# A change to a kernel

A Trainium2 kernel in raw Bass. Each change is traced through the code before it is run; then its result is given, and at the end why.

## The inputs

From the reference program:

~~~python
D_MODEL = 2048
BATCH = 1
SEQ = 256
DEPTH = 1
N_META = 16
BLOCK = 128
PAD = BLOCK - N_META
MIX_W = D_MODEL
GROUP_W = MIX_W // 4
SSM_W = GROUP_W
SSM_H = 16
SSM_G = SSM_W // SSM_H
SSM_P = 64
ML_HEADS = 4
ML_DH = GROUP_W // ML_HEADS
ML_CONV = 4
FX_HEADS = 4
FX_DH = GROUP_W // FX_HEADS
POOL_WINDOWS = (2, 4, 8, 16)
POOL_GW = GROUP_W // len(POOL_WINDOWS)
D_FF = 4 * D_MODEL
EPS = 1e-6
NEG = -1e30
IN_SPLIT = (SSM_W, GROUP_W, GROUP_W, GROUP_W, GROUP_W, ML_HEADS, ML_HEADS, GROUP_W, GROUP_W, GROUP_W, FX_HEADS, GROUP_W)
IN_COLS = sum(IN_SPLIT)
F32 = jnp.float32
_first_inputs = first_inputs
_narrow_inputs = first_inputs
DEPTH_2 = 2
MLA_HEADS = 8
MLA_NOPE_DIM = 128
MLA_ROPE_DIM = 64
MLA_V_DIM = 128
Q_LORA_RANK = 512
KV_LORA_RANK = 256
MLA_WIDTH = MLA_HEADS * MLA_V_DIM
RET_HEADS = 8
RET_QK_DIM = 128
RET_V_DIM = 128
RET_WIDTH = RET_HEADS * RET_V_DIM
RET_CHUNK = 128
MIX_WIDTH = MLA_WIDTH + RET_WIDTH
D_FF_2 = 4 * D_MODEL
Q_BLOCK = 128
def setup_inputs(seed=0):
    out = dict(first_inputs(seed))
    for name, value in second_inputs(seed + 1).items():
        if name != "x":
            out[name + "_2"] = value
    return out
def setup_inputs(seed=0):
    import zlib
    import numpy as np
    out = dict(_drawn_inputs(seed))
    spreads = {}
    factors = {'attn_norm_2': 8.0,
     'q_norm_2': 8.0,
     'kv_norm_2': 8.0,
     'w_uq_2': 4.157,
     'beta_attn_2': 64.0,
     'beta_ret_2': 8.0,
     'mlp_norm_2': 8.0,
     'final_norm_2': 7.726}
    for name, (base, spread) in spreads.items():
        noise = np.random.default_rng([zlib.crc32(name.encode()), seed]).standard_normal(out[name].shape)
        drawn = base * np.exp(spread * noise) if base else spread * noise
        out[name] = __import__('jax').numpy.asarray(drawn.astype(out[name].dtype))
    for name, factor in factors.items():
        out[name] = (out[name] * factor).astype(out[name].dtype)
    return out
~~~

## The kernel

This version passes the check below. Parts that the changes do not touch are left out, as marked.

~~~python
import math
from contextlib import ExitStack
import numpy as np
import concourse.bass as bass
from concourse import mybir
F32 = mybir.dt.float32
F32R = mybir.dt.float32r
I32 = mybir.dt.int32
ALU = mybir.AluOpType
ACT = mybir.ActivationFunctionType
AX = mybir.AxisListType
P = 128
D = 2048
KD = D // P
CHUNKS = D // 512
SEQ = 256
RT = SEQ // P
META = 16
L = META + SEQ
FF = 4 * D
EPS = 1e-6
# ... lines 22 to 28 left out
DH = 128
TAPS = 4
SSM_G, SSM_H, SSM_P = 32, 16, 64
ST = SSM_G * SSM_P // P
# ... lines 33 to 37 left out
W_IN2 = 4928
C_Q, C_KV, C_KR, C_RQ, C_RK, C_RV, C_RG = 0, 512, 768, 832, 1856, 2880, 3904
HEADS2 = 8
DN, DR = 128, 64
# ... lines 42 to 45 left out
V_PRE_MIX, V_PRE_FFN, V_LAM_RE, V_LAM_IM, V_LOG_DT, V_D, V_GLU_B, V_CONV, V_ML_G, V_POOL = (
    0, 16, 32, 48, 64, 80, 84, 92, 124, 128)
V_LAYER, V_PER_LAYER = 132, 54
V_ATTN, V_QN, V_KVN, V_BETA, V_MLP = 0, 16, 20, 22, 38
# ... lines 50 to 53 left out
def constants():
# ... lines 55 to 63 left out
    parts = dict(
        ident=np.eye(P),
        eps=np.full((P, 1), EPS),
# ... lines 67 to 73 left out
    at, place = 0, {}
# ... lines 75 to 78 left out
NORM = dict(ss=1, rsr=1, tr=8, trhi=8, xt=8)
STAGES = dict(
    first_norm=dict(ss=1, rsr=1, xn=2, tr=KD, trhi=KD, xt=KD), w_in1=dict(quad=10, tile=18, evA=36),
    w_out=dict(quad=5, half=1), post=dict(sq=RT, ssum=RT, ss=RT, mo0=CHUNKS, resid0=CHUNKS, resid=CHUNKS),
    pre_ffn=NORM, up=dict(quad=16, tile=48, uph=64, upd=64), down=dict(quad=16, sth=64, stl=64, half=1),
    col=dict(col=1), pre_attn=NORM, w_in2a=dict(quad=4, evA=4, evD=4, half=1),
# ... lines 85 to 92 stand in the diff
             5: (COL_MQ, T_MQ), 6: (COL_MQ + 512, T_MK), 7: (COL_PU, T_PU), 8: (COL_MQ + 1024, T_MV),
             9: (COL_MQ + 1536, T_MO)}
LAST = 9
def tiles_before(q):
    return 0 if q == 0 else 4 * (q - 1)
MIX_PANELS = [("mix", 0), ("glu", 0), ("glu", 1), ("mix", 1), ("glu", 2), ("glu", 3)] + [("mix", i) for i in range(2, 16)]
MIX_ORDER = (4, 5, 6, 7, 0, 1, 2, 3)
def mix_bank(r, n):
    return 4 * (n // 2) + 2 * r + n % 2
# ... lines 102 to 107 stand in the diff
class Steps:
    def __init__(self):
        self.n = {k: 0 for stage in STAGES.values() for k in stage}
        self.per_layer = {k: sum(STAGES[s].get(k, 0) for s in LAYER) for k in self.n}
        self.layer = None
    def stage(self, name):
        at = {}
        for k, steps in STAGES[name].items():
            n = self.n[k]
            at[k] = n if self.layer is None else self.layer * self.per_layer[k] + n
            self.n[k] = n + steps
        return at
    def peek(self, name):
        n = dict(self.n)
        at = self.stage(name)
        self.n = n
        return at
# ... lines 125 to 131 left out
def build(nc, A, out, place, n_const):
    with ExitStack() as ctx:
# ... lines 134 to 136 left out
        whi = sb("whi", [P, 2, 2048], F32R)
        wlo = sb("wlo", [P, 2, 2048], F32R)
        xT_at = -(-nc.sbuf_base // 32) * 32
        xT1 = sb("xT", [P, KD, 2, L], F32R)
        xT = xT1[:, :, :, :].rearrange("p k s t -> p (k s t)")[:, 0:KD * 2 * SEQ].rearrange(
            "p (k n) -> p k n", k=KD)
        under = nc.alloc_sbuf_tensor_at("under_xT", [P, KD * 2 * L], F32, offset=xT_at)
        stage_at = -(-nc.sbuf_base // 32) * 32
        stage = sb("stage", [P, 4, 2 * SEQ], F32R)
# ... lines 146 to 148 left out
        small = sb("small", [P, 2048])
        cst = sb("cst", [P, n_const])
        cols = sb("cols", [P, V_ALL])
        lcol = sb("lcol", [P, V_PER_LAYER])
        ss = sb("ss", [P, 24])
        ss_parts = ss[:, 16:24]
        rs = sb("rs", [P, 16])
        R_ATTN, R_Q, R_KV, R_MLA, R_FFN, R_POST = 0, 2, 4, 6, 8, 10
        ps = ctx.enter_context(nc.psum_tensor("ps", [P, 8, 512], F32))
        def const(name, rows=P):
            at, n = place[name]
            return cst[0:rows, at:at + n]
        ident = const("ident")
        eps = const("eps")
        select = const("select", HEADS1).rearrange("p (h n) -> p h n", h=HEADS1)
        def carve(mem, at, *shape):
            n = int(np.prod(shape))
            v = mem[:, at:at + n]
            if len(shape) == 2:
                return v.rearrange("p (a b) -> p a b", a=shape[0])
            if len(shape) == 3:
                return v.rearrange("p (a b c) -> p a b c", a=shape[0], b=shape[1])
            return v
        hT = carve(big, 0, FF // P, SEQ)
        pT = carve(big, 0, 36, L)
        WORK = 36 * L
# ... lines 175 to 179 left out
        zb = carve(big, WORK + 1024, 2, ST, 32)
# ... lines 181 to 203 left out
        FINE, COARSE = 16, L // 16
# ... lines 205 to 214 left out
        proj = carve(big, 0, RT, W_IN2)
        qn = carve(big, RT * W_IN2, RT, HEADS2, DN + DR)
        HW = RT * W_IN2 + RT * 1536
        qkT = carve(big, HW, 2, 512)
        soft = carve(big, HW + 1024, 2, 384)
        prob = carve(big, HW + 1792, 2, 384)
        probT = carve(big, HW + 2560, 2, 384)
        kv = carve(under, 4608, RT, HEADS2, 256)
        qrT = carve(small, 0, 2, SEQ)
        krT = carve(small, 512, SEQ)
# ... lines 225 to 230 stand in the diff
        pos_f = sb("pos_f", [P, RT])
        tq1, tq2 = carve(small, 1408, 8, 32), carve(small, 1664, 8, 32)
        up_lo = sb("up_lo", [P, 2, SEQ])
# ... lines 234 to 236 left out
        names = ["raw0", "raw1", "raw2", "raw3", "rawg0", "rawg1", "rawg2", "rawg3",
                 "ar", "bct", "bt", "bu", "bur", "col", "cols", "cpy", "ct", "cv1", "cv2", "dS", "em", "evA",
                 "evD", "evT", "fe", "fin", "fl", "fmix", "fn", "fp", "fsc", "ft", "fv", "fx", "g1", "g2",
                 "g3", "g4", "g5", "gel", "gn", "gsh", "gst", "hi", "hn", "ld_cst", "ld_dt", "dtr", "ld_gain", "ld_gb",
# ... lines 241 to 248 stand in the diff
            return ps[0:rows, bank, at:at + n]
        @block.sync
        def _(sp):
            st = Steps()
            def quad(Q, src, view, first=False):
                for u in range(4):
                    if not first:
                        sp.wait_ge(sig["lo"], 4 * Q + u - 3)
                    sp.dma_start(view(raw[:, u, :]), src(u)).then_inc(sig[f"raw{u}"], 16)
            def plain(width):
                return lambda slot: slot[:, 0:width]
            def tiled(k, width):
                return lambda slot: slot[:, 0:k * width].rearrange("p (k n) -> p k n", k=k)
# ... lines 262 to 265 left out
            def square(w, rows0, c0):
                return w[rows0:rows0 + 512, c0].rearrange("(k p) n -> p k n", p=P)
# ... lines 268 to 337 left out
            with sp.Fori(0, DEPTH2) as layer:
# ... lines 339 to 349 left out
                quad(st.stage("w_uq")["quad"], lambda u: w[u * P:u * P + P, :], plain(1536))
                w = of("w_ukv_2")
                quad(st.stage("w_ukv")["quad"], lambda u: w[(u % 2) * P:(u % 2) * P + P,
# ... lines 353 to 361 stand in the diff
                    st.stage(name)
                st.leave()
            for i in range(2 * RT):
                r, c = i // 2, slice(i % 2 * (D // 2), i % 2 * (D // 2) + D // 2)
                sp.wait_ge(sig["fin"], i + 1)
                sp.dma_start(out[0, r * P:(r + 1) * P, c], mo[:, r, c]).then_inc(sig["st_out"], 16)
            sp.wait_ge(sig["st_out"], 16 * 2 * RT)
        @block.tensor
        def _(pe):
            st = Steps()
            mm, tr = pe.matmul, pe.transpose
            def panel_rows(s, chunks, x_of, start, stop, at=0, bank_of=lambda r, n: 4 * r + n, free=None, half=False):
                for r in range(RT):
                    for part, w in ((0, whi), (0, wlo), (1, whi)):
                        for n, (c0, width) in enumerate(chunks):
                            bank = bank_of(r, n)
# ... lines 378 to 384 left out
            def xT_of(k):
                return lambda part, r: xT[:, k, part * SEQ + r * P:part * SEQ + (r + 1) * P]
            def need_panel(Q, u):
                pe.wait_ge(sig["lo"], 4 * Q + u + 1)
            def rows(name, ready=None, free=None, first=0, x_of=xT_of):
                at = st.stage(name)
                chunks = [(n * 512, 512) for n in range(4)]
                for k in range(KD):
                    need_panel(at["quad"], k)
                    if ready:
                        ready(k)
                    panel_rows(k % 2, chunks, x_of((first + k) % KD), k == 0, k == KD - 1, free=free if k == 0 else None,
                               half="half" in at and k == KD - 1).then_inc(sig["pan"], 1)
            def tile_banks(at, tile, ready):
                for b in range(KD // 2):
                    ready(b)
                    for j in range(2):
                        for r in range(RT):
                            last = tr(psum(b, P, at=SEQ * j + P * r), tile(2 * b + j, r), ident)
                    last.then_inc(sig["tr"], 1)
            def norm(name, resid):
                at = st.stage(name)
                tile_banks(at, lambda k, r: x[:, r, k * P:(k + 1) * P],
                           lambda b: pe.wait_ge(sig["resid"], resid["resid"] + b // 2 + 1))
                return at
            def tiles_left(at):
                return lambda r, n: pe.wait_ge(sig["xt"], at["xt"] + 4 * r + n + 1)
# ... lines 412 to 727 left out
            with pe.Fori(0, DEPTH2) as layer:
# ... lines 729 to 764 left out
                for k in range(4):
                    need_panel(at["quad"], k)
                    panel_rows(k % 2, [(0, 512), (512, 512), (1024, 512)],
                               lambda part, r: stage[:, k, part * SEQ + r * P:part * SEQ + (r + 1) * P],
                               k == 0, k == 3, bank_of=lambda r, n: Q_BANKS[r][n],
                               free=left_by_c if k == 0 else None, half=k == 3).then_inc(sig["pan"], 1)
                evq, at = at, st.stage("w_ukv")
                pe.wait_ge(sig["xt"], lora["xt"] + 3)
                def left_by_q(half):
                    def wait(r, n):
                        bank = 4 * r + 2 * half + n
# ... lines 776 to 778 left out
                for u in range(4):
                    half, k = divmod(u, 2)
                    need_panel(at["quad"], u)
                    panel_rows(u % 2, [(0, 512), (512, 512)], xT_of(k), k == 0, k == 1,
# ... lines 783 to 789 stand in the diff
                        pe.wait_ge(sig["evA"], evk["evA"] + 2)
                    if i == 8:
                        pe.wait_ge(sig["rope"], rope["rope"] + 2)
                    if i >= 2:
                        pe.wait_ge(sig["evT"], at["evT"] + (i if i >= 8 else i - 1))
# ... lines 795 to 810 left out
                def head_scores(i):
# ... lines 812 to 814 left out
                    if i >= 2:
                        pe.wait_ge(sig["dS"], at["dS"] + i - 1)
                    t = qkT[:, i % 2, :]
                    bank = 2 + i % 2
                    if i < 8:
                        mm(psum(bank, SEQ), t[:, SEQ:SEQ + P], t[:, 0:SEQ], start=True, stop=True)
                        last = mm(psum(bank, P, at=SEQ), t[:, SEQ + P:2 * SEQ], t[:, P:SEQ], start=True, stop=True)
                    else:
# ... lines 823 to 841 stand in the diff
                        v = [proj[:, r, C_RV + h * P:C_RV + (h + 1) * P] for r in range(RT)]
                    else:
# ... lines 844 to 856 stand in the diff
                    if 1 <= step < 17:
                        head_scores(step - 1)
                    if 2 <= step < 10:
                        head_values(step - 2)
                    if 11 <= step < 19:
# ... lines 862 to 877 stand in the diff
        @block.scalar
        def _(act):
            st = Steps()
            fn = act.activation
            def split(Q, u, width, used=True):
                act.wait_ge(sig[f"raw{u}"], 16 * (Q + 1))
                if used:
                    act.wait_ge(sig["pan"], 4 * Q + u - 1)
                act.copy(whi[:, u % 2, 0:width], raw[:, u, 0:width]).then_inc(sig["hi"], 1)
            def quad(Q, width, then={}, begun=0):
                for u in range(4):
                    if u >= begun:
                        split(Q, u, width)
                    if u + 1 in then:
                        then[u + 1]()
# ... lines 893 to 902 left out
            def norm_hi(at, gains, first=0, banks=range(KD // 2)):
                for b in banks:
                    act.wait_ge(sig["tr"], at["tr"] + b + 1)
                    for j in range(2):
                        k = (first + 2 * b + j) % KD
                        last = fn(xT[:, k, 0:SEQ], psum(b, SEQ, at=SEQ * j), ACT.Copy, scale=gains[:, k:k + 1])
                    last.then_inc(sig["trhi"], 1)
            def norm(name, gains, at_big, col):
                at = st.stage(name)
                def square(r):
                    fn(big[:, at_big + r * D:at_big + (r + 1) * D], x[:, r, :], ACT.Square,
                       accum_out=ss[:, col + r:col + r + 1])
                def scales():
                    square(1)
                    act.drain()
                    fn(rs[:, col:col + RT], ss[:, col:col + RT], ACT.Sqrt, scale=1.0 / D, bias=eps).then_inc(sig["ss"], 1)
                return at, square, {1: lambda: norm_hi(at, gains, banks=FIRST_BANKS),
                            2: lambda: (norm_hi(at, gains, banks=LAST_BANKS), square(0)), 3: scales}
# ... lines 921 to 924 left out
                Q, t0, u0 = at["quad"], at["tile"], at["upd"]
# ... lines 926 to 940 left out
            def down(last_tiles):
                at = st.stage("down")
                def four(i, between=None):
                    for u in range(4):
                        split(at["quad"] + i, u, D)
                        act.copy(stage[:, u, 0:SEQ], hT[:, bass.ds(i * 4 + u, 1), :].rearrange("p o n -> p (o n)"))\
                            .then_inc(sig["sth"], 1)
                        if u == 0 and between:
                            between()
                four(0, last_tiles)
                with act.Fori(1, STAGES["down"]["quad"]) as i:
                    four(i)
                return at
# ... lines 954 to 1181 left out
            with act.Fori(0, DEPTH2) as layer:
# ... lines 1183 to 1267 left out
                def decays(i):
                    if i >= 2:
                        act.wait_ge(sig["dS"], at["dS"] + i - 1)
                    fn(decay[:, i % 2, :], const("rel"), ACT.Exp, scale=LOG_GAMMA[i]).then_inc(sig["wr"], 1)
                def softmax(i):
                    m = i - 8
                    act.wait_ge(sig["nb"], at["nb"] + m + 1)
                    if m >= 2:
                        act.wait_ge(sig["xp"], at["xp"] + m - 1)
                    for r, (c0, c1) in enumerate(((0, P), (P, 384))):
# ... lines 1278 to 1324 stand in the diff
            fn(big[:, 4096:6144], x[:, 0, :], ACT.Square, accum_out=ss[:, 0:1])
            act.wait_ge(sig["resid"], st.n["resid"])
            fn(big[:, 6144:8192], x[:, 1, :], ACT.Square, accum_out=ss[:, 1:2])
            act.drain()
            fn(rs[:, 0:RT], ss[:, 0:RT], ACT.Sqrt, scale=1.0 / D, bias=eps).then_inc(sig["ss"], 1)
        @block.vector
        def _(dve):
            st = Steps()
            tt, ts, stt, copy = dve.tensor_tensor, dve.tensor_scalar, dve.scalar_tensor_tensor, dve.tensor_copy
            MUL, ADD, SUB = ALU.mult, ALU.add, ALU.subtract
            def split(Q, u, width):
                dve.wait_ge(sig["hi"], 4 * Q + u + 1)
                tt(wlo[:, u % 2, 0:width], raw[:, u, 0:width], whi[:, u % 2, 0:width].bitcast(F32), SUB).then_inc(sig["lo"], 1)
            def quad(Q, width, then={}, begun=0):
                for u in range(4):
                    if u >= begun:
                        split(Q, u, width)
                    if u + 1 in then:
                        then[u + 1]()
# ... lines 1344 to 1353 left out
            def norm_lo(at, gains, first=0, banks=range(KD // 2)):
                for b in banks:
                    dve.wait_ge(sig["trhi"], at["trhi"] + b + 1)
                    for j in range(2):
                        k = (first + 2 * b + j) % KD
                        last = stt(xT[:, k, SEQ:2 * SEQ], psum(b, SEQ, at=SEQ * j), gains[:, k:k + 1],
                                   xT[:, k, 0:SEQ].bitcast(F32), MUL, SUB)
                    last.then_inc(sig["xt"], 1)
# ... lines 1362 to 1414 left out
            def add_to_x(name, at, pan, scale=None):
                st.stage(name)
                for r in range(RT):
                    complete(r, at, pan)
                    for n in range(CHUNKS):
                        c = slice(n * 512, (n + 1) * 512)
                        if scale:
                            last = stt(x[:, r, c], psum(4 * r + n), scale(r), x[:, r, c], MUL, ADD)
                        else:
                            last = tt(x[:, r, c], x[:, r, c], psum(4 * r + n), ADD)
                        if r:
                            last.then_inc(sig["resid"], 1)
# ... lines 1427 to 1801 left out
            with dve.Fori(0, DEPTH2) as layer:
# ... lines 1803 to 1846 left out
                def q_rows():
                    dve.wait_ge(sig["pan"], 4 * q["quad"] + 4)
                    flat = qn[:, 1, :, :].rearrange("p h n -> p (h n)")
                    for bank in Q_LEAVE[1]:
                        n = Q_BANKS[1].index(bank)
                        ts(flat[:, n * 512:(n + 1) * 512], psum(bank), rs[:, R_Q + 1:R_Q + 2], None, MUL).then_inc(sig["evD"], 1)
                k = st.stage("w_ukv")
                quad(k["quad"], 1024, {1: q_rows})
                for half in range(2):
                    dve.wait_ge(sig["pan"], 4 * k["quad"] + 2 * half + 2)
                    for n in range(2):
                        ts(kv[:, 1, 4 * half + 2 * n:4 * half + 2 * n + 2, :].rearrange("p h n -> p (h n)"),
# ... lines 1859 to 1865 stand in the diff
                    bank = 2 + i % 2
                    s_ = soft[:, i % 2, :]
                    if i >= 2:
                        if i < 10:
                            dve.wait_ge(sig["vv"], at["vv"] + i - 1)
                        else:
                            dve.wait_ge(sig["pr"], at["pr"] + m - 1)
# ... lines 1873 to 1876 left out
                    else:
# ... lines 1878 to 1882 left out
                        ts(hl[:, m, 0:RT], hl[:, m, 6:6 + RT], -MLA_SCALE, None, MUL).then_inc(sig["nb"], 1)
                def weights(i):
                    m = i - 8
                    dve.wait_ge(sig["xp"], at["xp"] + m + 1)
                    if m >= 2:
# ... lines 1888 to 1916 stand in the diff
            dve.wait_ge(sig["ss"], st.n["ss"] + 1)
            dve.reciprocal(rs[:, 0:RT], rs[:, 0:RT])
            dve.wait_ge(sig["ld_gain"], 48)
            dve.drain()
            for r in range(RT):
                for c in (slice(0, D // 2), slice(D // 2, D)):
                    stt(mo[:, r, c], x[:, r, c], rs[:, r:r + 1], gain[:, c], MUL, MUL).then_inc(sig["fin"], 1)
        @block.gpsimd
        def _(pool):
            st = Steps()
            tt, ts = pool.tensor_tensor, pool.tensor_scalar
            MUL, ADD, SUB = ALU.mult, ALU.add, ALU.subtract
            with nc.allow_non_contiguous_dma(reason="vectors and small blocks"):
                first = P + 1
                pool.dma_start(cst[:, 0:first], A["constants"][:, 0:first]).then_inc(sig["ld_cst"], 16)
                for c, part in enumerate(("re", "im")):
                    b = A[f"ssm_b_{part}"].rearrange("o g p h -> (o g p) h").rearrange("(j q) h -> q j h", q=P)
                    pool.dma_start(load_b[:, c, :, :], b).then_inc(sig["ld_ssm"], 16)
                    cc = A[f"ssm_c_{part}"].rearrange("o g h p -> (o g h) p").rearrange("(a q) p -> q a p", q=P)
# ... lines 1936 to 2024 left out
                def add_first(at):
                    for n in range(CHUNKS):
                        pool.wait_ge(sig["mo0"], at["mo0"] + n + 1)
                        c = slice(n * 512, (n + 1) * 512)
                        tt(x[:, 0, c], x[:, 0, c], mo[:, 0, c], ADD).then_inc(sig["resid0"], 1)
# ... lines 2030 to 2033 left out
                add_first(at)
                pool.wait_ge(sig["resid"], CHUNKS)
# ... lines 2036 to 2041 stand in the diff
                    tt(t2, x2, sin, MUL)
                    pool.drain()
# ... lines 2044 to 2051 left out
                with pool.Fori(0, DEPTH2) as layer:
# ... lines 2053 to 2055 left out
                    first_panels("w_in2a")
                    b = st.stage("w_in2b")
                    for name in ("w_in2c", "lora_norm"):
# ... lines 2059 to 2065 stand in the diff
                    for r in range(RT):
                        rotate(proj[:, r, C_RQ:C_RV].rearrange("p (h n) -> p h n", h=16), 64,
                               wide(rcos, r, 16, 32, 64), wide(rsin, r, 16, 32, 64), t1, t2)
                        last = rotate(proj[:, r, C_KR:C_RQ].rearrange("p (h n) -> p h n", h=1), 32,
                                      wide(rcos, r, 1, 0, 32), wide(rsin, r, 1, 0, 32), t1[:, 0:1, 0:32], t2[:, 0:1, 0:32])
                    last.then_inc(sig["rope"], 1)
                    pool.wait_ge(sig["evA"], q["evA"] + 3)
                    pool.wait_ge(sig["evD"], q["evD"] + 3)
# ... lines 2074 to 2113 stand in the diff
                    for name in ("down", "add_ffn"):
                        st.stage(name)
                    st.leave()
                pool.wait_ge(sig["resid"], CHUNKS * (2 + 2 * DEPTH2 - 1))
# ... lines 2118 to 2122 left out
    for part in (PI_A, PI_B, PI_C):
# ... lines 2124 to 2145 left out
~~~

## The check

Each version is built for the chip and then run in the instruction-level simulator with its race detector on. The run must end, and the outputs must be finite and agree with the reference within bounds. A version can fail by a data race, a semaphore race, a deadlock, NaN or inf, wrong values, a read of memory that it has not written, or a refusal by the build. The simulator fills memory that was never written with NaN and refuses most reads of bytes that still belong to an earlier tile.

## Change 1, to the kernel above

~~~diff
--- before.py
+++ after.py
@@ -85,8 +85,9 @@
     w_in2b=dict(quad=4, evA=4, evD=4, half=1), w_in2c=dict(quad=2, evA=2, evD=2, half=1),
     lora_norm=dict(ss=1, rsr=1, tr=3, trhi=3, xt=3), w_uq=dict(quad=1, evA=3, evD=3, half=1),
     w_ukv=dict(quad=1, evA=4, evD=4), rope=dict(rope=2),
-    heads=dict(tT=16, evT=16, sc=16, wr=8, dS=16, nb=8, pr=8, xp=8, pt=8, vv=16, oo=16),
-    mixed=dict(gn=1, gsq=1, grc=1, ret=1, msum=1, mx=1, mla=1, tr=8, trhi=8, xt=8), w_o=dict(quad=4, half=1),
+    heads=dict(tT=16, evT=16, sc=16, wr=8, dS=16, nb=8, pr=8, xp=8, pt=8, vv=16, oo=8, om=8,
+               gn=1, gsq=1, grc=1, ret=4, rtr=4, rhi=4, rlo=4),
+    mixed=dict(mx=1, mla=1, tr=4, trhi=4, xt=4), w_o=dict(quad=4),
     add_o=dict(resid=CHUNKS), add_ffn=dict(resid=CHUNKS))
 U_STAGE, GATE_STAGE = 0, 1
 PROJECTED = {0: (COL_U, T_U), 2: (COL_FQ, T_FQ), 3: (COL_FQ + 512, T_FK), 4: (COL_FQ + 1024, T_FV),
@@ -102,6 +103,12 @@
 LAYER = ("col", "pre_attn", "w_in2a", "w_in2b", "w_in2c", "lora_norm", "w_uq", "w_ukv", "rope",
          "heads", "mixed", "w_o", "add_o", "pre_ffn", "up", "down", "add_ffn")
 FIRST_BANKS, LAST_BANKS = range(0, 4), range(4, 8)
+W_O_PANELS = [(0, "ret", 0), (0, "ret", 1), (1, "ret", 0), (1, "ret", 1),
+              (0, "mla", 0), (0, "mla", 1), (1, "mla", 0), (1, "mla", 1)]
+W_O_PANELS += [(c, kind, half) for c in (2, 3) for kind in ("ret", "mla") for half in (0, 1)]
+W_O_TILE = dict(ret=0, mla=HEADS2)
+def values_bank(i):
+    return 6 if i == 14 else 7
 LATENT_BANKS = (2, 3, 7)
 Q_BANKS = ((2, 3, 0), (6, 4, 5))
 Q_LEAVE = ((0, 2, 3), (4, 5, 6))
@@ -225,6 +232,8 @@
         decay = carve(small, 768, 2, SEQ)
         hl = sb("hl", [P, 8, 8])
         gstat = carve(small, 1344, 4, 16)
+        moments = carve(small, 1920, 16, 2)
+        stats6 = carve(small, 1952, RT, 6)
         rope_cs = sb("rope_cs", [P, 4 * 96])
         rcos, rsin = [carve(rope_cs, RT * 96 * i, RT, 96) for i in range(2)]
         top_row = carve(rope_cs, 0, L)
@@ -241,8 +250,8 @@
                  "ld_pos", "ld_pw", "ld_rows", "ld_ssm", "ld_x", "ld_xm", "ld_xr", "lo", "mix", "mlx", "msc", "g3f", "fxs", "fxl", "pxs", "pxl", "sxs", "sxl", "mxs", "mxl",
                  "msq", "mst", "mtr", "mx", "nb", "nh", "nv", "oo", "pan", "pl", "pm", "pr", "prm_a", "prm_b",
                  "pt", "pw", "resid", "rope", "rot", "rota", "sc", "sg", "sm", "ss", "st_out", "sth", "stl",
-                 "tT", "tr", "trhi", "upd", "uph", "vev", "vtr", "vv", "wm", "wr", "xn", "xp",
-                 "xt", "gsq", "grc", "ret", "msum", "mla", "half", "rsr", "tile", "sq", "ssum", "yps", "yst", "yt", "prm_c", "s5rot", "yev", "ld_x1", "ld_cst2", "evG", "ld_rows2", "zeros", "cpy2", "rawh0", "rawh1", "rawh2", "rawh3", "xmn", "mo0", "resid0", "zb", "zs"]
+                 "tT", "tr", "trhi", "upd", "uph", "vev", "vtr", "vv", "om", "rtr", "rhi", "rlo", "wm", "wr", "xn", "xp",
+                 "xt", "gsq", "grc", "ret", "mla", "half", "rsr", "tile", "sq", "ssum", "yps", "yst", "yt", "prm_c", "s5rot", "yev", "ld_x1", "ld_cst2", "evG", "ld_rows2", "zeros", "cpy2", "rawh0", "rawh1", "rawh2", "rawh3", "xmn", "mo0", "resid0", "zb", "zs"]
         sig = {n: ctx.enter_context(nc.semaphore(n)) for n in names}
         block = ctx.enter_context(nc.Block())
         def psum(bank, n=512, rows=P, at=0):
@@ -353,9 +362,12 @@
                                                      (u // 2) * 1024:(u // 2) * 1024 + 1024], plain(1024))
                 w = of("w_o_2")
                 Q = st.stage("w_o")["quad"]
-                for part, rows0 in ((0, HEADS2 * P), (1, 0)):
-                    with sp.Fori(0, 2) as i:
-                        quad(Q + 2 * part + i, lambda u: w[bass.ds(i * 512 + rows0 + u * P, P), :], plain(D))
+                with sp.Fori(0, 2) as i:
+                    quad(Q + i, lambda u: w[bass.ds(HEADS2 * P - i * HEADS2 * P + u % 2 * 512, 512),
+                                            u // 2 * 512:u // 2 * 512 + 512].rearrange("(k p) n -> p k n", p=P), tiled(4, 512))
+                with sp.Fori(0, 2) as i:
+                    quad(Q + 2 + i, lambda u: square(w, (1 - u // 2) * HEADS2 * P + u % 2 * 512, bass.ds(1024 + i * 512, 512)),
+                         tiled(4, 512))
                 mlp(of("w_up_2"), of("w_down_2"))
                 for name in ("col", "pre_attn", "lora_norm", "rope", "heads", "mixed", "add_o", "pre_ffn",
                              "add_ffn"):
@@ -783,7 +795,7 @@
                                bank_of=lambda r, n: 4 * r + 2 * half + n,
                                free=left_by_q(half) if k == 0 else None).then_inc(sig["pan"], 1)
                 evk, rope = at, st.stage("rope")
-                at = st.stage("heads")
+                heads = at = st.stage("heads")
                 def head_transposes(i):
                     if i == 0:
                         pe.wait_ge(sig["rope"], rope["rope"] + 1)
@@ -823,19 +835,19 @@
                         for r, c0 in ((0, 0), (1, P)):
                             keys = (r + 1) * P
                             mm(psum(bank, keys, at=c0), t[:, r * P:(r + 1) * P], t[:, SEQ:SEQ + keys], start=True, stop=False)
-                            last = mm(psum(bank, keys, at=c0), qrT[0:DR, i % 2, r * P:(r + 1) * P], krT[0:DR, 0:keys],
+                            last = mm(psum(bank, keys, at=c0), qrT[:, i % 2, r * P:(r + 1) * P], krT[:, 0:keys],
                                       start=False, stop=True)
                     last.then_inc(sig["sc"], 1)
                 def prob_transposes(i):
                     m = i - 8
                     pe.wait_ge(sig["pr"], at["pr"] + m + 1)
-                    if m >= 2:
-                        pe.wait_ge(sig["pt"], at["pt"] + m - 1)
+                    if m:
+                        pe.wait_ge(sig["pt"], at["pt"] + m)
                     for b in range(3):
-                        last = tr(psum(4 + i % 2, P, at=b * P), prob[:, i % 2, b * P:(b + 1) * P], ident)
+                        last = tr(psum(4, P, at=b * P), prob[:, i % 2, b * P:(b + 1) * P], ident)
                     last.then_inc(sig["xp"], 1)
                 def head_values(i):
-                    h = i % 8
+                    h, bank = i % 8, values_bank(i)
                     if i < 8:
                         pe.wait_ge(sig["dS"], at["dS"] + i + 1)
                         p = soft[:, i % 2, :]
@@ -844,13 +856,44 @@
                         pe.wait_ge(sig["pt"], at["pt"] + i - 8 + 1)
                         p = probT[:, i % 2, :]
                         v = [kv[:, r, h, DN:2 * DN] for r in range(RT)]
-                    if i:
+                    if i == 0:
+                        pe.wait_ge(sig["evD"], evk["evD"] + 4)
+                    elif i <= 8:
                         pe.wait_ge(sig["oo"], at["oo"] + i)
                     else:
-                        pe.wait_ge(sig["evD"], evk["evD"] + 4)
-                    mm(psum(7, P), p[:, 0:P], v[0], start=True, stop=True)
-                    mm(psum(7, P, at=P), p[:, P:SEQ], v[0], start=True, stop=False)
-                    mm(psum(7, P, at=P), p[:, SEQ:384], v[1], start=False, stop=True).then_inc(sig["vv"], 1)
+                        pe.wait_ge(sig["om"], at["om"] + min(i - 8, 6))
+                    mm(psum(bank, P), p[:, 0:P], v[0], start=True, stop=True)
+                    mm(psum(bank, P, at=P), p[:, P:SEQ], v[0], start=True, stop=False)
+                    mm(psum(bank, P, at=P), p[:, SEQ:384], v[1], start=False, stop=True).then_inc(sig["vv"], 1)
+                def retention_transposes(p):
+                    pe.wait_ge(sig["ret"], at["ret"] + p + 1)
+                    if p:
+                        pe.wait_ge(sig["rlo"], at["rlo"] + p)
+                    for j in range(2):
+                        c = C_RQ + (2 * p + j) * P
+                        for r in range(RT):
+                            last = tr(psum(5, P, at=SEQ * j + P * r), proj[:, r, c:c + P], ident)
+                    last.then_inc(sig["rtr"], 1)
+                mixed, w_o = st.peek("mixed"), st.peek("w_o")
+                def w_o_panel(n, kks=range(4)):
+                    c, kind, half = W_O_PANELS[n]
+                    if kks[0] == 0:
+                        need_panel(w_o["quad"], n)
+                        if n < 2:
+                            pe.wait_ge(sig["rlo"], heads["rlo"] + 2 * n + 2)
+                        if n == 2:
+                            pe.wait_ge(sig["dS"], heads["dS"] + 16)
+                        if kind == "mla":
+                            pe.wait_ge(sig["xt"], mixed["xt"] + 2 * half + 2)
+                    for r in range(RT):
+                        for kk in kks:
+                            k = W_O_TILE[kind] + 4 * half + kk
+                            for part, w in ((0, whi), (0, wlo), (1, whi)):
+                                last = mm(psum(2 * c + r), xT_of(k)(part, r), w[:, n % 2, kk * 512:kk * 512 + 512],
+                                          start=kind == "ret" and half == kk == part == 0 and w is whi,
+                                          stop=kind == "mla" and half == 1 and kk == 3 and part == 1)
+                    if kks[-1] == 3:
+                        last.then_inc(sig["pan"], 1)
                 for step in range(16 + 4):
                     if step < 16:
                         head_transposes(step)
@@ -862,16 +905,37 @@
                         prob_transposes(step - 3)
                     if 12 <= step:
                         head_values(step - 4)
+                    if 12 <= step < 16:
+                        retention_transposes(step - 12)
+                    if step >= 16:
+                        w_o_panel((step - 16) // 2, range(2) if step % 2 == 0 else range(2, 4))
                 at = st.stage("mixed")
-                def mixer(b):
-                    if b == 0:
-                        pe.wait_ge(sig["ret"], at["ret"] + 1)
-                    if b == 4:
-                        pe.wait_ge(sig["mla"], at["mla"] + 1)
-                tile_banks(at, lambda k, r: qn[:, r, k - 8, 0:DN] if k >= 8 else
-                           proj[:, r, C_RQ + k * P:C_RQ + (k + 1) * P], mixer)
-                rows("w_o", free=tiles_left(at), first=8)
-                at = norm("pre_ffn", st.stage("add_o"))
+                st.stage("w_o")
+                def mla_transposes():
+                    pe.wait_ge(sig["mla"], at["mla"] + 1)
+                    for b in range(4):
+                        for j in range(2):
+                            for r in range(RT):
+                                last = tr(psum(4 + b, P, at=SEQ * j + P * r), qn[:, r, 2 * b + j, 0:DN], ident)
+                        last.then_inc(sig["tr"], 1)
+                w_o_panel(2)
+                mla_transposes()
+                added = st.stage("add_o")["resid"]
+                at = st.stage("pre_ffn")
+                def x_transposes(b):
+                    pe.wait_ge(sig["resid"], added + b // 2 + 1)
+                    for j in range(2):
+                        for r in range(RT):
+                            k = 2 * b + j
+                            last = tr(psum(b, P, at=SEQ * j + P * r), x[:, r, k * P:(k + 1) * P], ident)
+                    last.then_inc(sig["tr"], 1)
+                for n in range(3, len(W_O_PANELS)):
+                    if n == 15:
+                        for b in range(6):
+                            x_transposes(b)
+                    w_o_panel(n)
+                for b in range(6, 8):
+                    x_transposes(b)
                 down(up(at))
                 st.stage("add_ffn")
                 st.leave()
@@ -1278,47 +1342,66 @@
                         last = fn(prob[:, i % 2, c0:c1], soft[:, i % 2, c0:c1], ACT.Exp, scale=MLA_SCALE,
                                   bias=hl[:, m, r:r + 1], accum_out=hl[:, m, 2 + r:3 + r])
                     last.then_inc(sig["pr"], 1)
-                def head_out(i):
-                    h = i % 8
-                    act.wait_ge(sig["vv"], at["vv"] + i + 1)
-                    o = psum(7, SEQ).rearrange("p (r n) -> p r n", r=RT)
-                    if i < 8:
-                        last = act.copy(proj[:, :, C_RQ + h * P:C_RQ + (h + 1) * P], o)
-                    else:
-                        act.wait_ge(sig["pt"], at["pt"] + i - 8 + 1)
-                        for r in range(RT):
-                            fn(proj[:, r, C_RK + h * P:C_RK + (h + 1) * P], o[:, r, :], ACT.Square,
-                               scale=hl[:, h, 4 + r:5 + r], accum_out=gstat[:, 3, 8 * r + h:8 * r + h + 1])
-                            last = fn(qn[:, r, h, 0:DN], o[:, r, :], ACT.Copy, scale=hl[:, h, 4 + r:5 + r])
-                    last.then_inc(sig["oo"], 1)
+                def retention_out(h):
+                    act.wait_ge(sig["vv"], at["vv"] + h + 1)
+                    act.copy(proj[:, :, C_RQ + h * P:C_RQ + (h + 1) * P],
+                             psum(values_bank(h), SEQ).rearrange("p (r n) -> p r n", r=RT)).then_inc(sig["oo"], 1)
+                def retention_hi(p):
+                    act.wait_ge(sig["rtr"], at["rtr"] + p + 1)
+                    for h in (2 * p, 2 * p + 1):
+                        last = fn(xT[:, h, 0:SEQ], psum(5, SEQ, at=SEQ * (h % 2)), ACT.Copy,
+                                  scale=lcol[:, V_BETA + HEADS2 + h:V_BETA + HEADS2 + h + 1])
+                    last.then_inc(sig["rhi"], 1)
                 for step in range(16 + 4):
                     if step < 16:
                         transposed(step)
                     if 1 <= step < 9:
                         decays(step - 1)
                     if 2 <= step < 10:
-                        head_out(step - 2)
+                        retention_out(step - 2)
+                    if step == 5:
+                        split(w_o["quad"], 0, D)
+                    if step == 10:
+                        act.wait_ge(sig["gn"], at["gn"] + 1)
+                        fn(gstat[:, 2, :], moments[:, :, 1], ACT.Sqrt, bias=eps).then_inc(sig["gsq"], 1)
+                    if 13 <= step < 17:
+                        retention_hi(step - 13)
                     if 10 <= step < 18:
                         softmax(step - 2)
-                    if 12 <= step:
-                        head_out(step - 4)
-                    if step == 16:
-                        act.wait_ge(sig["gn"], mixed["gn"] + 1)
-                        fn(gstat[:, 2, :], gstat[:, 1, :], ACT.Sqrt, scale=1.0 / P, bias=eps).then_inc(sig["gsq"], 1)
-                    if step == 18:
-                        split(w_o["quad"], 0, D)
-                mixed, at = st.stage("mixed"), st.stage("w_o")
-                def mixed_hi():
-                    act.wait_ge(sig["msum"], mixed["msum"] + 1)
+                    if step == 14:
+                        split(w_o["quad"], 1, D)
+                heads, mixed, at = at, st.stage("mixed"), st.stage("w_o")
+                def w_o_split(n):
+                    split(at["quad"] + n // 4, n % 4, D)
+                def mla_scales():
+                    act.wait_ge(sig["om"], heads["om"] + HEADS2)
+                    for r in range(RT):
+                        fn(proj[:, r, C_RK:C_RV].rearrange("p (h n) -> p h n", h=HEADS2), qn[:, r, :, 0:DN], ACT.Square,
+                           accum_out=ss[:, R_MLA + r:R_MLA + r + 1])
+                    act.drain()
                     fn(rs[:, R_MLA:R_MLA + RT], ss[:, R_MLA:R_MLA + RT], ACT.Sqrt, scale=1.0 / (HEADS2 * DN), bias=eps)\
                         .then_inc(sig["mx"], 1)
-                    norm_hi(mixed, lcol[:, V_BETA:V_BETA + KD], first=8)
-                quad(at["quad"], D, {1: mixed_hi}, begun=1)
-                with act.Fori(1, 4) as i:
-                    quad(at["quad"] + i, D)
+                def mla_hi():
+                    for b in range(4):
+                        act.wait_ge(sig["tr"], mixed["tr"] + b + 1)
+                        for h in (2 * b, 2 * b + 1):
+                            last = fn(xT[:, HEADS2 + h, 0:SEQ], psum(4 + b, SEQ, at=SEQ * (h % 2)), ACT.Copy,
+                                      scale=lcol[:, V_BETA + h:V_BETA + h + 1])
+                        last.then_inc(sig["trhi"], 1)
+                w_o_split(2)
+                mla_scales()
+                w_o_split(3)
+                w_o_split(4)
+                mla_hi()
+                for n in range(5, len(W_O_PANELS)):
+                    w_o_split(n)
+                w_o_done = 4 * at["quad"] + len(W_O_PANELS)
                 st.stage("add_o")
                 pre, _, then = norm("pre_ffn", lcol[:, V_MLP:V_MLP + KD], 12288, R_FFN)
-                down(up(then))
+                def first_hi():
+                    act.wait_ge(sig["pan"], w_o_done)
+                    norm_hi(pre, lcol[:, V_MLP:V_MLP + KD], banks=FIRST_BANKS)
+                down(up({**then, 1: first_hi}))
                 st.stage("add_ffn")
                 st.leave()
             act.wait_ge(sig["resid"], st.n["resid"] - CHUNKS + 1)
@@ -1859,7 +1942,7 @@
                            psum(4 + 2 * half + n), rs[:, R_KV + 1:R_KV + 2], None, MUL).then_inc(sig["evD"], 1)
                 st.stage("rope")
                 at = st.stage("heads")
-                mixed = st.peek("mixed")
+                w_o = st.peek("w_o")
                 def scores(i):
                     m = i - 8
                     dve.wait_ge(sig["sc"], at["sc"] + i + 1)
@@ -1888,29 +1971,81 @@
                         dve.wait_ge(sig["vv"], at["vv"] + i - 1)
                     dve.reciprocal(hl[:, m, 4:4 + RT], hl[:, m, 2:2 + RT])
                     copy(probT[:, i % 2, :], psum(4 + i % 2, 384)).then_inc(sig["pt"], 1)
-                for step in range(16 + 4):
+                def moments_of(h):
+                    dve.wait_ge(sig["oo"], at["oo"] + h + 1)
+                    for r in range(RT):
+                        dve.bn_stats(stats6[:, r, :], proj[:, r, C_RQ + h * P:C_RQ + (h + 1) * P])
+                    dve.drain()
+                    for r in range(RT):
+                        last = dve.bn_aggr(moments[:, 8 * r + h, :], stats6[:, r, :])
+                    dve.drain()
+                    return last
+                def retention_lo(p):
+                    dve.wait_ge(sig["rhi"], at["rhi"] + p + 1)
+                    for h in (2 * p, 2 * p + 1):
+                        last = stt(xT[:, h, SEQ:2 * SEQ], psum(5, SEQ, at=SEQ * (h % 2)),
+                                   lcol[:, V_BETA + HEADS2 + h:V_BETA + HEADS2 + h + 1], xT[:, h, 0:SEQ].bitcast(F32), MUL, SUB)
+                    last.then_inc(sig["rlo"], 1)
+                def mla_out(i):
+                    h = i % 8
+                    dve.wait_ge(sig["vv"], at["vv"] + i + 1)
+                    o = psum(values_bank(i), SEQ).rearrange("p (r n) -> p r n", r=RT)
+                    for r in range(RT):
+                        last = ts(qn[:, r, h, 0:DN], o[:, r, :], hl[:, h, 4 + r:5 + r], None, MUL)
+                    last.then_inc(sig["om"], 1)
+                for step in range(16 + 5):
+                    if 13 <= step:
+                        mla_out(step - 5)
+                    if step == 10:
+                        moments_of(7).then_inc(sig["gn"], 1)
                     if 1 <= step < 17:
                         scores(step - 1)
+                    if 3 <= step < 10:
+                        moments_of(step - 3)
+                    if step == 6:
+                        split(w_o["quad"], 0, D)
+                    if step == 10:
+                        dve.wait_ge(sig["gsq"], at["gsq"] + 1)
+                        dve.reciprocal(gstat[:, 2, :], gstat[:, 2, :]).then_inc(sig["grc"], 1)
                     if 11 <= step < 19:
                         weights(step - 3)
-                    if step == 17:
-                        dve.wait_ge(sig["gsq"], mixed["gsq"] + 1)
-                        dve.reciprocal(gstat[:, 2, :], gstat[:, 2, :]).then_inc(sig["grc"], 1)
-                mixed, heads, at = st.stage("mixed"), at, st.stage("w_o")
-                split(at["quad"], 0, D)
-                dve.wait_ge(sig["oo"], heads["oo"] + 16)
-                dve.tensor_reduce(ss[:, R_MLA:R_MLA + RT], gstat[:, 3, :].rearrange("p (r h) -> p r h", r=RT), AX.X, ADD)\
-                    .then_inc(sig["msum"], 1)
+                    if 13 <= step < 17:
+                        retention_lo(step - 13)
+                    if step == 15:
+                        split(w_o["quad"], 1, D)
+                    if step == 19:
+                        split(w_o["quad"], 2, D)
+                mixed, at = st.stage("mixed"), st.stage("w_o")
+                def w_o_split(n):
+                    split(at["quad"] + n // 4, n % 4, D)
+                def mla_lo():
+                    for b in range(4):
+                        dve.wait_ge(sig["trhi"], mixed["trhi"] + b + 1)
+                        for h in (2 * b, 2 * b + 1):
+                            last = stt(xT[:, HEADS2 + h, SEQ:2 * SEQ], psum(4 + b, SEQ, at=SEQ * (h % 2)),
+                                       lcol[:, V_BETA + h:V_BETA + h + 1], xT[:, HEADS2 + h, 0:SEQ].bitcast(F32), MUL, SUB)
+                        last.then_inc(sig["xt"], 1)
+                def add_columns(c):
+                    dve.wait_ge(sig["pan"], 4 * at["quad"] + (6, 8, 12, 16)[c])
+                    cc = slice(512 * c, 512 * c + 512)
+                    for r in range(RT):
+                        last = tt(x[:, r, cc], x[:, r, cc], psum(2 * c + r), ADD)
+                    last.then_inc(sig["resid"], 1)
                 dve.wait_ge(sig["mx"], mixed["mx"] + 1)
                 dve.reciprocal(rs[:, R_MLA:R_MLA + RT], rs[:, R_MLA:R_MLA + RT])
                 dve.drain()
                 for r in range(RT):
                     last = ts(qn[:, r, :, 0:DN], qn[:, r, :, 0:DN], rs[:, R_MLA + r:R_MLA + r + 1], None, MUL)
                 last.then_inc(sig["mla"], 1)
-                quad(at["quad"], D, {1: lambda: norm_lo(mixed, lcol[:, V_BETA:V_BETA + KD], first=8)}, begun=1)
-                with dve.Fori(1, 4) as i:
-                    quad(at["quad"] + i, D)
-                add_to_x("add_o", at, 4 * at["quad"] + 16)
+                w_o_split(3)
+                w_o_split(4)
+                mla_lo()
+                for n in range(5, len(W_O_PANELS)):
+                    w_o_split(n)
+                    if n in (7, 9, 13):
+                        add_columns((7, 9, 13).index(n))
+                add_columns(3)
+                st.stage("add_o")
                 at = down(up(norm("pre_ffn", lcol[:, V_MLP:V_MLP + KD], R_FFN, 2, "up")))
                 add_to_x("add_ffn", at, 4 * at["quad"] + 64, ffn_scale)
                 st.leave()
@@ -2036,6 +2171,9 @@
                 gains(A["g_post_ffn"])
                 st.stage("down")
                 add_first(st.stage("post"))
+                pool.wait_ge(sig["resid"], 2 * CHUNKS)
+                pool.memset(small[DR:P, 0:3 * SEQ], 0.0)
+                pool.drain()
                 def rotate(head, half, cos, sin, t1, t2):
                     x1, x2 = head[..., 0:half], head[..., half:2 * half]
                     tt(t1, x1, sin, MUL)
@@ -2059,7 +2197,7 @@
                         st.stage(name)
                     q = st.stage("w_uq")
                     st.stage("w_ukv")
-                    rope, heads, mixed = st.stage("rope"), st.stage("heads"), st.stage("mixed")
+                    rope, heads = st.stage("rope"), st.stage("heads")
                     pool.wait_ge(sig["evA"], b["evA"] + 2)
                     pool.wait_ge(sig["evD"], b["evD"] + 2)
                     t1, t2 = carve(big, HW, 16, 64), carve(big, HW + 1024, 16, 64)
@@ -2074,40 +2212,24 @@
                     for r in range(RT):
                         last = rotate(qn[:, r, :, DN:DN + DR], 32, wide(rcos, r, 8, 0, 32), wide(rsin, r, 8, 0, 32), tq1, tq2)
                     last.then_inc(sig["rope"], 1)
-                    pool.wait_ge(sig["oo"], heads["oo"] + 8)
-                    ret = proj[:, :, C_RQ:C_RK].rearrange("p r (h n) -> p r h n", h=HEADS2)
-                    sq = proj[:, :, C_RV:C_RG].rearrange("p r (h n) -> p r h n", h=HEADS2)
-                    heads8 = lambda i, r: gstat[:, i, 8 * r:8 * r + 8]
-                    over = lambda v: v.unsqueeze(2).to_broadcast([P, HEADS2, P])
-                    def totals(dst):
-                        n = P // 4
-                        while n:
-                            pool.drain()
-                            to = sq[:, :, :, 0:n] if n > 1 else dst
-                            last = tt(to, sq[:, :, :, 0:n], sq[:, :, :, n:2 * n], ADD)
-                            n //= 2
-                        return last
-                    means, variances = (gstat[:, i, :].rearrange("p (r h n) -> p r h n", r=RT, n=1) for i in range(2))
-                    tt(sq[:, :, :, 0:64], ret[:, :, :, 0:64], ret[:, :, :, 64:P], ADD)
-                    totals(means)
+                    pool.wait_ge(sig["grc"], heads["grc"] + 1)
+                    for r in range(RT):
+                        y = proj[:, r, C_RQ:C_RQ + 2 * P].rearrange("p (h n) -> p h n", h=2)
+                        tt(y, y, moments[:, 8 * r:8 * r + 2, 0:1].to_broadcast([P, 2, P]), SUB)
                     pool.drain()
-                    ts(gstat[:, 0, :], gstat[:, 0, :], 1.0 / P, None, MUL)
-                    pool.drain()
-                    for r in range(RT):
-                        tt(ret[:, r, :, :], ret[:, r, :, :], over(heads8(0, r)), SUB)
-                    pool.drain()
-                    for r in range(RT):
-                        tt(sq[:, r, :, :], ret[:, r, :, :], ret[:, r, :, :], MUL)
-                    pool.drain()
-                    tt(sq[:, :, :, 0:64], sq[:, :, :, 0:64], sq[:, :, :, 64:P], ADD)
-                    totals(variances).then_inc(sig["gn"], 1)
-                    for r in range(RT):
-                        tt(proj[:, r, C_RQ:C_RK], proj[:, r, C_RQ:C_RK], proj[:, r, C_RG:W_IN2], MUL)
-                    pool.drain()
-                    pool.wait_ge(sig["grc"], mixed["grc"] + 1)
-                    for r in range(RT):
-                        last = tt(ret[:, r, :, :], ret[:, r, :, :], over(heads8(2, r)), MUL)
-                    last.then_inc(sig["ret"], 1)
+                    for p in range(4):
+                        for h in (2 * p, 2 * p + 1):
+                            for r in range(RT):
+                                y, i = proj[:, r, C_RQ + h * P:C_RQ + (h + 1) * P], 8 * r + h
+                                if p:
+                                    ts(y, y, moments[:, i, 0:1], gstat[:, 2, i:i + 1], SUB, MUL)
+                                else:
+                                    ts(y, y, gstat[:, 2, i:i + 1], None, MUL)
+                        pool.drain()
+                        c = slice(C_RQ + 2 * p * P, C_RQ + 2 * (p + 1) * P)
+                        g = slice(C_RG + 2 * p * P, C_RG + 2 * (p + 1) * P)
+                        tt(proj[:, :, c], proj[:, :, c], proj[:, :, g], MUL).then_inc(sig["ret"], 1)
+                    st.stage("mixed")
                     for name in ("w_o", "add_o", "pre_ffn"):
                         st.stage(name)
                     first_panels("up")
~~~

### Trace

1. Hunks in order.
- STAGES: heads gets `oo=8, om=8` and ret/rtr/rhi/rlo=4; mixed shrinks to four tr/trhi/xt; w_o loses `half`.
- `W_O_PANELS`, `values_bank` (bank 6 for i=14, otherwise 7).
- `moments` at small 1920..1951, `stats6` at 1952..1963; new semaphores om, rtr, rhi, rlo; msum removed.
- SP: w_o loaded as 512-column square panels.
- PE: rope product over 128 rows; `prob_transposes` moved to bank 4 alone with wait `pt + m`; new `head_values` waits; `retention_transposes` in bank 5; `w_o_panel` in banks 2c+r; mla transposes in banks 4..7; x transposes interleaved with w_o.
- ACT: `retention_out`, `retention_hi`, sqrt at step 10, mla scales and hi.
- DVE: bn_stats moments, `retention_lo`, `mla_out`, `mla_lo`, `add_columns`. The body of `weights` is context.
- Pool: memset of small rows 64..127, columns 0..767; normalisation and gate by pairs of heads.

2. Small memory. `tq2` ends at 1664+256 = 1920, where `moments` begins; 1920+32 = 1952, where `stats6` begins; 1952+12 = 1964 < 2048. No overlap among the printed carves. The memset covers qrT (0..511) and krT (512..767), which are exactly the columns the 128-row product now reads on rows 64..127. It starts at partition 64, after `resid` 2*CHUNKS, and is drained. PE waits on `rope`, incremented later by Pool, so the zeros are there.

3. Retention values. PE `head_values(i)` for 1..8 waits `oo + i`, and ACT raises oo once per head 0..7 at steps 2..9. `head_values(8)` at step 12 needs oo 8: met. For i=9 the wait is om 1, raised by DVE `mla_out(8)` at DVE step 13, first in the step, after vv 9 from PE step 12. For i=14, bank 6, om 6; for i=15, `min(7, 6)` = 6, and bank 7 was last used by i=13, whose evacuation is om 6. Correct.

4. Moments. DVE at step 9 runs `moments_of(6)`, and at step 10 `moments_of(7)` with oo 8, raised by ACT step 9. Each has a drain between bn_stats and bn_aggr and one after. ACT step 10 waits gn 1, then raises gsq; DVE step 10 waits gsq before its reciprocal and raises grc. ACT reaches the sqrt before `softmax(8)`, so no cycle: ACT needs only DVE's first action of step 10.

5. Probability transposes. PE now writes:
`last = tr(psum(4, P, at=b * P), prob[:, i % 2, ...], ident)`
for every i, and raises xp. DVE's consumer in `weights(i)` is still:
`copy(probT[:, i % 2, :], psum(4 + i % 2, 384)).then_inc(sig["pt"], 1)`.
Question: do the banks agree? i=8: writer 4, reader 4. i=9: writer 4, reader 5. i=10: both 4. i=15: writer 4, reader 5. Every odd head reads bank 5, which holds no probabilities. So probT for heads 9, 11, 13, 15 is wrong on every schedule.

6. What does bank 5 hold, and is the access ordered? Before heads it holds the w_ukv product (r=1, half 0, n=1, `4*r + 2*half + n` = 5), so the first stray read finds written, finite data. The next writer is `retention_transposes(0)`.
PE step 12 order: `head_transposes(12)`, `head_scores(11)`, `prob_transposes(9)` (xp becomes 2), `head_values(8)` (waits pt 1), `retention_transposes(0)` into columns 0..511 of bank 5, waiting only `ret + 1`; with p=0 there is no rlo wait.
DVE step 12: `scores(11)`, `weights(9)`, which waits xp 2 and reads columns 0..383 of bank 5, then raises pt 2.

7. Does another wait order them? The ret 1 increment comes from Pool after grc 1, which DVE raised at its step 10, before `weights(9)`. PE's wait in `head_scores(11)` is dS+10, covering the DVE scores before step 12. `head_values(8)` wants pt 1, from `weights(8)` at DVE step 11. The first PE wait for pt 2 is `prob_transposes(10)` or `head_values(9)`, at step 13, after the bank 5 writes. In the other direction, `weights(9)` waits xp 2, raised before the transposes into bank 5. Nothing orders the PE write with the DVE read of the same bytes.
The Trainium skill on PSUM says that a TensorE write and a VectorE read in one bank and quadrant at once are a collision raised as an error, so this is also a bank conflict.

8. Later odd heads. `weights(11)` at DVE step 14 waits xp 4, while ACT `retention_hi(1)` at step 14 reads bank 5 after rtr 2: two reads of one bank by two engines with no order either. `retention_transposes(2)` waits rlo 2, which DVE raises after `weights(11)`, so that write is ordered. The first unordered write is the one for head 9.

9. w_o. Step 16 starts panel 0 in banks 0 and 1; `head_scores(15)` in the same step precedes it on PE, and the last head transposes were in step 15. The score wait lines after evT are left out. Panel 2 uses banks 2 and 3 after dS 16. Mla transposes into banks 4..7 wait `mla`, raised by DVE after all its evacuations. `add_columns` counts 6, 8, 12, 16: column 0 ends with panel 5, column 1 with panel 7. x transposes 0..5 need resid 3 at most, which DVE raises after panel 11, before panel 15. No cycle appears.

10. Weighing. The reader of bank `4 + i % 2` was left behind when the writer moved to bank 4. Its value error is certain, but it would show only by comparison at the end. The missing order between `weights(9)` and `retention_transposes(0)` exists on every schedule in terms of waits, and it is met in the first layer at step 12, during the run with the race detector on. The forecast is a data race on PSUM bank 5, with wrong values behind it.

Verdict before the run: it fails with a data race (chance of passing: 2 in 100).

### Result

The version failed with a data race.

~~~text
PsumBankConflict: PSUM bank conflict (core 0): DVE READ(ps) and the earlier PE WRITE(ps) both use PSUM bank 5, partitions 0-31, and nothing orders them: the earlier instruction is PE instruction #7384 and engine DVE is only synchronized with PE instructions through #7377.
Prior Instruction I-6179 :  PE Matmult out=[dt.float32@ps_set+2944:[[4096, 128], [1, 128]]] in=[dt.float32@cst_set:[[2177, 128], [1, 128]], dt.float32@big_set+5888:[[16384, 128], [1, 128]]] start_tensor_calc=True stop_tensor_calc=True is_transpose=True tile_size=(128, 128) tile_position=(0, 0)  update:S[rtr]++1
Current Instruction I-11251 : DVE TensorCopy out=[dt.float32@big_set+15872:[[16384, 128], [1, 384]]] in=[dt.float32@ps_set+2560:[[4096, 128], [1, 384]]]  update:S[pt]++1
~~~

## Trying a fix

Steps 5 to 7 found it. The earlier write, `ps_set+2944` from `big_set+5888`, is the last transpose of `retention_transposes(0)`, at bank 5 column 384. The current read, `ps_set+2560`, is the stale `4 + i % 2` copy into `probT` slot 1. The reader must follow the writer to bank 4.

~~~diff
--- before.py
+++ after.py
@@ -1971,5 +1971,5 @@
                         dve.wait_ge(sig["vv"], at["vv"] + i - 1)
                     dve.reciprocal(hl[:, m, 4:4 + RT], hl[:, m, 2:2 + RT])
-                    copy(probT[:, i % 2, :], psum(4 + i % 2, 384)).then_inc(sig["pt"], 1)
+                    copy(probT[:, i % 2, :], psum(4, 384)).then_inc(sig["pt"], 1)
                 def moments_of(h):
                     dve.wait_ge(sig["oo"], at["oo"] + h + 1)
~~~

Both sides now use bank 4: the copy waits `xp` m+1, and the next transposes wait `pt` m, so they alternate. Bank 5 passes from `rtr` to `rhi` to `rlo`. No count or space changes, and `weights(i-1)` precedes the PE step that needs it, so no cycle appears. The risk is a second fault hidden by the first, in later `w_o` panels, the left-out users of `small`, or the new moments; the printed waits and banks recount cleanly. Chance of passing: 88 in 100.

The patched version passed the check.

The run confirms that the patched version passes the whole check, although it was not run on a chip. The patch cures the fault: reader and writer share bank 4, and `xp` and the wait for `pt` + m, already in the change, order them in both directions. It adds no wait and gives up no part of the change or any overlap. The printed lines show no second place where a reader kept its old bank.

## Why change 1 failed

The rule is that two engines' accesses to one PSUM bank in one quadrant of partitions need an order, whichever comes first. When a bank is handed to a new product, each old reader on another engine must be ordered with the new write. The check does not go by columns: the named pair touches disjoint columns, while the first three transposes of `retention_transposes(0)` overlap the read.

Before the change, writer and reader both rotated over banks 4 and 5, guarded by `xp` and `pt`. The retention values already passed through bank 7 during the heads, but their transposes after normalisation and gating were made only in `mixed`, after the heads.

A chip would be harmed: odd heads take stale or foreign values on any schedule, and the Trainium skill's PSUM page makes a TensorE write against a VectorE read in one bank and quadrant at once a hardware error.

The trace in hindsight. Steps 5 to 7 decided it. One detail of step 7 is false: the wait for dS + 10 in `head_scores(11)` covers the DVE scores only through `scores(9)` at DVE step 10. `scores(10)` at DVE step 11 is covered by the wait for pt 1 in `head_values(8)`, because DVE runs it before `weights(8)`. The verdict does not depend on it.

Step 9 leaves the evT lines open, and step 6 assumes that the unprinted head transposes do not use bank 5. The wrong values of step 5 and the two unordered reads of step 8 come from the same leftover line, and the patched version has neither. It differs from the failing version in that line alone, so its pass supports the waits accepted in steps 2 to 4 and in step 9 as the change wrote them.

To carry over. When a change collapses a two-bank PSUM rotation to one bank and gives the freed bank to another product, check the bank expression of every reader on the other engines, including readers that appear in the diff only as context, and then check what orders the new writer after them.
